# A change to a kernel

A Trainium2 kernel in Tile. Each change is traced through the code before it is run; then its result is given, and at the end why.

## The inputs

From the reference program:

~~~python
D_MODEL = 1024
BATCH = 1
SEQ = 1024
DEPTH = 1
CHUNK = 64
Q_BLOCK = 128
SB_HEADS = 8
SB_HEAD_DIM = 64
SB_WIDTH = SB_HEADS * SB_HEAD_DIM
DA_HEADS = 4
DA_HEAD_DIM = 64
DA_V_DIM = 2 * DA_HEAD_DIM
DA_QK_WIDTH = DA_HEADS * 2 * DA_HEAD_DIM
DA_V_WIDTH = DA_HEADS * DA_V_DIM
D_FF = 2816
N_SUB = 3
EPS = 1e-6
NEG = -1e30
IN_SIZES = (SB_WIDTH, SB_WIDTH, SB_WIDTH, DA_QK_WIDTH, DA_QK_WIDTH, DA_V_WIDTH, D_MODEL, D_MODEL)
IN_WIDTH = sum(IN_SIZES)
IN_SPLITS = tuple(int(v) for v in np.cumsum(IN_SIZES)[:-1])
kernel_name = "hybrid_stickbreak_diffattn_macaron_block"
_drawn_inputs = setup_inputs
def setup_inputs(seed: int = 0) -> dict:
    key = jax.random.key(seed)
    ks = jax.random.split(key, 24)
    f32 = jnp.float32
    def dense(k, shape, fan_in):
        return jax.random.normal(k, shape, f32) * fan_in ** -0.5
    L, D, F = DEPTH, D_MODEL, D_FF
    return {
        "x": jax.random.normal(ks[0], (BATCH, SEQ, D), f32),
        "c": jax.random.normal(ks[1], (BATCH, D), f32),
        "w_ada": dense(ks[2], (L, D, N_SUB * 3 * D), D),
        "b_ada": 0.01 * jax.random.normal(ks[3], (L, N_SUB * 3 * D), f32),
        "norm_pre": 1.0 + 0.05 * jax.random.normal(ks[4], (L, N_SUB, D), f32),
        "norm_post": 1.0 + 0.05 * jax.random.normal(ks[5], (L, N_SUB, D), f32),
        "ffn1_w_gate": dense(ks[6], (L, D, F), D),
        "ffn1_w_up": dense(ks[7], (L, D, F), D),
        "ffn1_w_down": dense(ks[8], (L, F, D), F),
        "w_in": dense(ks[9], (L, D, IN_WIDTH), D),
        "da_lambda_q1": 0.1 * jax.random.normal(ks[10], (L, DA_HEAD_DIM), f32),
        "da_lambda_k1": 0.1 * jax.random.normal(ks[11], (L, DA_HEAD_DIM), f32),
        "da_lambda_q2": 0.1 * jax.random.normal(ks[12], (L, DA_HEAD_DIM), f32),
        "da_lambda_k2": 0.1 * jax.random.normal(ks[13], (L, DA_HEAD_DIM), f32),
        "da_subln": 1.0 + 0.05 * jax.random.normal(ks[14], (L, DA_V_DIM), f32),
        "w_branch_sb": dense(ks[15], (L, SB_WIDTH, D), SB_WIDTH),
        "w_branch_da": dense(ks[16], (L, DA_V_WIDTH, D), DA_V_WIDTH),
        "w_out": dense(ks[17], (L, D, D), D),
        "ffn2_w_gate": dense(ks[18], (L, D, F), D),
        "ffn2_w_up": dense(ks[19], (L, D, F), D),
        "ffn2_w_down": dense(ks[20], (L, F, D), F),
    }
def setup_inputs(seed=0):
    import zlib
    import numpy as np
    out = dict(_drawn_inputs(seed))
    spreads = {}
    factors = {'b_ada': 3.752,
     'da_lambda_q1': 198.08,
     'da_subln': 3.326,
     'da_lambda_q2': 40.2,
     'da_lambda_k2': 8.0}
    for name, (base, spread) in spreads.items():
        noise = np.random.default_rng([zlib.crc32(name.encode()), seed]).standard_normal(out[name].shape)
        drawn = base * np.exp(spread * noise) if base else spread * noise
        out[name] = __import__('jax').numpy.asarray(drawn.astype(out[name].dtype))
    for name, factor in factors.items():
        out[name] = (out[name] * factor).astype(out[name].dtype)
    return out
~~~

## The kernel

This version passes the check below. Parts that the changes do not touch are left out, as marked.

~~~python
import math
from contextlib import ExitStack
import numpy as np
import concourse.bacc as bacc
import concourse.bass as bass
import concourse.tile as tile
from concourse import mybir
from concourse.bass_utils import run_bass_kernel_spmd
from concourse.masks import make_identity
F32 = mybir.dt.float32
F32R = mybir.dt.float32r
BF16 = mybir.dt.bfloat16
AF = mybir.ActivationFunctionType
ALU = mybir.AluOpType
PSUM = bass.MemoryType.PSUM
DRAM = bass.MemoryType.DRAM
P = 128
D = 1024
S = 1024
NK = D // P
NT = S // P
HALF = 512
DFF = 2816
NFF = DFF // P
EPS = 1e-6
NEG = -1e30
# ... lines 27 to 34 stand in the diff
    nc = tc.nc
    V, ACT, PE, POOL, SP = nc.vector, nc.scalar, nc.tensor, nc.gpsimd, nc.sync
    const = ctx.enter_context(tc.tile_pool(name="const", bufs=1))
# ... lines 38 to 43 stand in the diff
    ones = const.tile([P, P], F32, name="ones")
    V.memset(ones, 1.0)
    cT = const.tile([P, NK], F32, name="cT")
    SP.dma_start(cT, A["cT"])
    csil = const.tile([P, NK], F32, name="csil")
    ACT.activation(csil, cT, AF.Silu)
    badaT = const.tile([P, 72], F32, name="badaT")
    npreT = const.tile([P, 3 * NK], F32, name="npreT")
    eps = const.tile([P, 1], F32, name="eps")
# ... lines 53 to 56 left out
    h_dram = [dram.tile([NT, P, D], F32, name=f"h_dram{i}") for i in range(2)]
    def mod_acc(mp, j):
        acc = mp.tile([P, D], F32, name="macc", tag="row", bufs=ROWS)
        for k in range(NK):
            w = mp.tile([P, D], F32, name="wada", tag="row", bufs=ROWS)
# ... lines 62 to 64 left out
            else:
                V.scalar_tensor_tensor(acc, w, csil[:, k:k + 1], acc, ALU.mult, ALU.add)
            yield
        yield
        yield
        return acc
    def mod_col(mp, psum, j):
        acc = yield from mod_acc(mp, j)
        ps = psum.tile([P, HALF], F32, name="mps", tag="y")
        for k in range(NK):
            PE.matmul(ps[:, k:k + 1], acc[:, k * P:(k + 1) * P], ones[:, 0:1], start=True, stop=True)
        t = const.tile([P, NK], F32, name=f"modcol{j}")
        V.tensor_add(t, ps[:, :NK], badaT[:, j * NK:(j + 1) * NK])
        return t
    def mods(mp, psum, i):
        b = yield from mod_col(mp, psum, 3 * i)
        sc = yield from mod_col(mp, psum, 3 * i + 1)
        a = const.tile([P, NK], F32, name=f"acol{i}")
        V.scalar_tensor_tensor(a, sc, 1.0, npreT[:, i * NK:(i + 1) * NK], ALU.add, ALU.mult)
# ... lines 84 to 90 stand in the diff
        SP.dma_start(npr, A["npost"][i:i + 1, :].broadcast_to([P, D]))
        for n in range(2):
            sl = slice(n * HALF, (n + 1) * HALF)
            ps = psum.tile([P, HALF], F32, name="gps", tag="y")
# ... lines 95 to 105 stand in the diff
        SP.dma_start(raw, src)
        h = (pool or wpool).tile([P, D], F32R, name="wsH", tag=tag + "H", bufs=bufs)
        l = (pool or wpool).tile([P, D], F32R, name="wsL", tag=tag + "L", bufs=bufs)
        ACT.copy(h, raw)
        eng.tensor_sub(l, raw, h.bitcast(F32))
        return h, l
    def rstd_of(src, parts=1):
        junk = mpool.tile([P, D], BF16, name="junk", tag="junk", bufs=1)
        ss = mpool.tile([P, 2], F32, name="ss", tag="ss", bufs=4)
        w = D // parts
        for n in range(parts):
            ACT.activation(junk[:, n * w:(n + 1) * w], src[:, n * w:(n + 1) * w], AF.Square, scale=1.0 / 32.0, accum_out=ss[:, n:n + 1])
        if parts == 2:
            V.tensor_add(ss[:, 0:1], ss[:, 0:1], ss[:, 1:2])
        sq = mpool.tile([P, 1], F32, name="sq", tag="sq", bufs=4)
        ACT.activation(sq, ss[:, 0:1], AF.Sqrt, bias=eps)
        r = mpool.tile([P, 1], F32, name="rs", tag="rs", bufs=4)
# ... lines 123 to 129 stand in the diff
        if eng is ACT:
# ... lines 131 to 137 stand in the diff
        H, L = u_tile("H", k, half), u_tile("L", k, half)
        V.tensor_copy(H, u32)
        eng.tensor_sub(L, u32, H.bitcast(F32))
        U[k, half] = (H, L)
    def transposed(psum, hn, k, half, tag):
        ps = psum.tile([P, HALF], F32, name="tps", tag=tag)
        for q in range(4):
            PE.transpose(ps[:, q * P:(q + 1) * P], hn[4 * half + q][:, k * P:(k + 1) * P], ident)
        return ps
    def transpose_half(mp, psum, hn, half, ab, ks=range(NK), tag="gu", **kw):
        for k in ks:
            modulate(mp, transposed(psum, hn, k, half, tag), k, half, ab, **kw)
            yield
    def mm3(ps, pairs):
        n = len(pairs)
        for i, ((aH, aL), (bH, bL)) in enumerate(pairs):
            PE.matmul(ps, aH, bH, start=i == 0, stop=False)
            PE.matmul(ps, aH, bL, start=False, stop=False)
            PE.matmul(ps, aL, bH, start=False, stop=i == n - 1)
    def wproj(ps, w, half):
        H, L = w
        mm3(ps, [((H[:, k * P:(k + 1) * P], L[:, k * P:(k + 1) * P]), U[k, half]) for k in range(NK)])
    def post_norm_tile(y, g, res, dst, parts=1, tail=False):
        r = rstd_of(y, parts)
        cuts = [slice(0, HALF), slice(HALF, D)] if tail else [slice(0, D)]
        for c in cuts:
            V.scalar_tensor_tensor(y[:, c], y[:, c], r, g[:, c], ALU.mult, ALU.mult)
# ... lines 165 to 260 stand in the diff
    xt = []
# ... lines 262 to 268 stand in the diff
        SP.dma_start(npreT, A["npreT"])
        for t in range(4):
            pre_norm(xt[t], ACT)
# ... lines 272 to 282 stand in the diff
                    if kq == 0 and i == 0:
                        V.tensor_scalar_mul(m, w[:, i], cs)
# ... lines 285 to 304 stand in the diff
                load_x(t)
            ps = psum.tile([P, HALF], F32, name="mps0", tag="y")
            for i in range(4):
                PE.matmul(ps[:, i:i + 1], ms[cb][:, i * P:(i + 1) * P], ones[:, 0:1], start=True, stop=True)
            V.tensor_add(bcol[:, ks], ps[:, 0:2], badaT[:, ks])
# ... lines 310 to 334 stand in the diff
    yp.close()
def mixer(e):
    class N:
        pass
    n = N()
    n.__dict__.update(e)
    tc, nc, A, wpool, dram, U = n.tc, n.nc, n.A, n.wpool, n.dram, n.U
    V, ACT, PE, POOL, SP = nc.vector, nc.scalar, nc.tensor, nc.gpsimd, nc.sync
# ... lines 343 to 350 stand in the diff
                self.srcs = srcs
                self.order = (0, 1)
                self.w = None
                self.it = None
            def load(self):
                if self.w is None:
                    self.w = [split(s) for s in self.srcs]
            def step(self):
                if self.it is None:
                    self.load()
                    self.it = self.run()
                return next(self.it, self) is not self
            def product(self, ps, pairs):
                n = len(pairs)
                for i, ((aH, aL), (bH, bL)) in enumerate(pairs):
                    PE.matmul(ps, aH, bH, start=i == 0, stop=False)
                    yield
                    PE.matmul(ps, aH, bL, start=False, stop=False)
                    yield
                    PE.matmul(ps, aL, bH, start=False, stop=i == n - 1)
                    if i < n - 1:
                        yield
            def columns(self, half):
                ps = psum.tile([P, HALF], F32, name="pps", tag="gu")
                H, L = self.w[0]
# ... lines 376 to 381 left out
        class QJob(Job):
            def __init__(self, block, scale):
                super().__init__([A["win"][block]])
                self.scale = scale
            def half(self, half):
# ... lines 387 to 389 left out
                sl = slice(half * HALF, (half + 1) * HALF)
# ... lines 391 to 394 left out
        class KJob(Job):
            def __init__(self, block):
                super().__init__([A["win"][block]])
            def half(self, half):
                if half == 0:
                    self.out = (pa.tile([P, 2, S], F32R, name="kd", tag="kd", bufs=2),
                                pa.tile([P, 2, S], F32R, name="kl", tag="kl", bufs=2))
                kd, kl = self.out
                sl = slice(half * HALF, (half + 1) * HALF)
# ... lines 404 to 409 left out
        class GateJob(Job):
            def __init__(self, gi, c):
                super().__init__([A["win"][24 + gi * 8 + c]])
                self.dst = g_d[gi, c]
# ... lines 414 to 418 left out
        class VJob(Job):
            def __init__(self, branch, c):
                super().__init__([A["wv"][branch, c, kh] for kh in range(2)])
                self.sb = branch == 0
            def half(self, half):
# ... lines 424 to 426 left out
                for t in range(4 * half, 4 * half + 4):
                    ts = slice((t % 4) * P, (t % 4 + 1) * P)
                    ps = psum.tile([P, HALF], F32, name="vps", tag="z", bufs=3)[:, :256]
                    pairs = []
                    for k in range(NK):
                        uH, uL = U[k, half]
                        cs = slice((k % 4) * 256, (k % 4 + 1) * 256)
                        wH, wL = self.w[k // 4]
                        pairs.append(((uH[:, ts], uL[:, ts]), (wH[:, cs], wL[:, cs])))
                    yield from self.product(ps, pairs)
                    src = ps.rearrange("p (h d) -> p h d", d=HD) if self.sb else ps
                    H, L = (v[:, t, :, 0], v[:, t, :, 1]) if self.sb else (v[:, t, 0], v[:, t, 1])
# ... lines 439 to 445 left out
        keep = [False]
# ... lines 447 to 469 left out
        def pieces(qb):
            L = (qb + 1) * P
            return L, [(c0, min(c0 + HALF, L)) for c0 in range(0, L, HALF)]
        def av(w0, w1, j, fill):
            def transpose(g):
                ps = psum.tile([P, 2, 256], F32, name="trp", tag="tr", bufs=2)
                for i in range(2):
                    kb = 2 * g + i
                    ks = slice(kb * P, (kb + 1) * P)
                    if kb <= 2 * j:
                        PE.transpose(ps[:, i, :P], w0[:, ks], ident)
                    last_pe[0] = PE.transpose(ps[:, i, P:], w1[:, ks], ident)
                tH = mp.tile([P, 2, 256], F32R, name="tH", tag="tH", bufs=3)
                tL = mp.tile([P, 2, 256], F32R, name="tL", tag="tL", bufs=3)
                if g < j:
                    ACT.copy(tH, ps)
                    V.tensor_sub(tL, ps, tH.bitcast(F32))
                else:
                    ACT.copy(tH[:, 0], ps[:, 0])
                    V.tensor_sub(tL[:, 0], ps[:, 0], tH[:, 0].bitcast(F32))
                    ACT.copy(tH[:, 1, P:], ps[:, 1, P:])
                    V.tensor_sub(tL[:, 1, P:], ps[:, 1, P:], tH[:, 1, P:].bitcast(F32))
                return tH, tL
            nxt = transpose(0)
            mms = yield
            for g in range(j + 1):
                tH, tL = nxt
# ... lines 497 to 499 left out
                for i in range(2):
                    kb = 2 * g + i
                    last = kb == 2 * j + 1
                    qs = slice(P, 256) if last else slice(0, 256)
                    mms(0, kb, tH[:, i, qs], qs, kb == 0, False)
                for i in range(2):
                    kb = 2 * g + i
                    last = kb == 2 * j + 1
# ... lines 508 to 516 left out
        def sb_weights(hp, par, j, q, k, fill):
            ws = []
            for qb in (2 * j, 2 * j + 1):
                L, cuts = pieces(qb)
                be = mp.tile([P, S], F32, name="be", tag="wa", bufs=4)
# ... lines 522 to 544 left out
        def da_weights(h, j, q, k, fill):
            slope = 2.0 ** (-8.0 * (h + 1) / DA_HEADS)
            ws = []
            for qb in (2 * j, 2 * j + 1):
                L, cuts = pieces(qb)
# ... lines 550 to 568 left out
                r2 = mp.tile([P, 1], F32, name="r2", tag="r2", bufs=4)
# ... lines 570 to 608 left out
        first = [cur[0], cur[1], vjob]
        for job in first:
            job.load()
        half1 = n.pending(pa, psum, tag="tr", mtag="gt", bufs=2)
        for half in range(2):
            for job in first:
                for i, _ in enumerate(job.half(half)):
                    if half == 0 and job is vjob and i % 12 == 0:
                        next(half1, None)
# ... lines 618 to 624 stand in the diff
        SP.dma_start(mask_sb, A["mask_sb"])
        dist = mp.tile([P, S], F32, name="dist")
        SP.dma_start(dist, A["dist"])
        subT = mp.tile([P, 1], F32, name="subT")
        SP.dma_start(subT, A["subT"])
        subs = mp.tile([P, 1], F32, name="subs")
        V.tensor_scalar_mul(subs, subT, 1.0 - LAMBDA_INIT)
        lam = mp.tile([P, 1], F32, name="lam")
        e2 = []
        for i in range(2):
            lq = mp.tile([P, HD], F32, name=f"lq{i}", tag="lq", bufs=2)
            SP.dma_start(lq, A[f"lq{i + 1}"].broadcast_to([P, HD]))
            lk = mp.tile([P, HD], F32, name=f"lk{i}", tag="lk", bufs=2)
            SP.dma_start(lk, A[f"lk{i + 1}"].broadcast_to([P, HD]))
# ... lines 639 to 646 left out
        gates = [GateJob(g // 8, g % 8) for g in range(16)]
# ... lines 648 to 652 left out
        for u in range(8):
            sb = u < 4
            if u == 4:
                with tc.issue_after(last_act[0].ins):
                    load = ACT.add_instruction(mybir.InstLoadActFuncSet(
# ... lines 658 to 668 left out
            steps = [(par, j) for par in range(2) for j in range(NT // 2)] if sb else [(0, j) for j in range(NT // 2)]
# ... lines 670 to 679 left out
            for si, (par, j) in enumerate(steps):
                if carry is not None:
                    next(carry[0])
                if sb:
                    ws = sb_weights(u, par, j, q, k, fill)
                else:
                    ws = da_weights(u - 4, j, q, k, fill)
# ... lines 687 to 692 left out
                it = av(ws[0], ws[1], j, fill)
                if sb:
# ... lines 695 to 697 left out
            if u == 7:
                si = len(steps)
                next(carry[0])
                carry[1]()
            if nxt is not None:
                while any(x in jobs for x in nxt):
                    advance(1)
            cur = nxt
        while jobs:
# ... lines 707 to 713 stand in the diff
        for half in range(2):
            sl = slice(half * HALF, (half + 1) * HALF)
            ys = []
# ... lines 717 to 723 stand in the diff
                        ACT.copy(H, raw[:, i])
                        V.tensor_sub(L, raw[:, i], H.bitcast(F32))
                        row.append((H, L))
                ys.append(row)
            mT = []
            for c2 in range(NK // 2):
                wb = [split(A[w][c2]) for w in ("wbs", "wbd")]
                for ci in range(2):
                    c = 2 * c2 + ci
                    parts = []
                    for br in range(2):
                        wH, wL = wb[br]
                        gt = mp.tile([P, HALF], F32, name="gt2", tag="gt2", bufs=4)
                        SP.dma_start(gt, g_d[br, c, :, sl])
                        ACT.activation(gt, gt, AF.Sigmoid)
                        ps = psum.tile([P, HALF], F32, name="bps", tag="gu")
                        mm3(ps, [((wH[:, k * 256 + ci * P:k * 256 + (ci + 1) * P], wL[:, k * 256 + ci * P:k * 256 + (ci + 1) * P]),
# ... lines 741 to 750 left out
            for q in range(2):
                ns = slice(q * HALF, (q + 1) * HALF)
                wo = [split(A["wo"][q, kp], *((mp, "wx", 2) if q == 1 and kp < 2 else ())) for kp in range(4)]
                if (half, q) == (1, 1):
                    list(n.transpose_half(mp, psum, hn, 0, n.ab[2]))
                for t in range(4):
                    ts = slice(t * P, (t + 1) * P)
                    ps = psum.tile([P, HALF], F32, name="ops", tag="y")
                    mm3(ps, [((mT[k][0][:, ts], mT[k][1][:, ts]),
                              (wo[k // 2][0][:, (k % 2) * HALF:(k % 2 + 1) * HALF], wo[k // 2][1][:, (k % 2) * HALF:(k % 2 + 1) * HALF]))
                             for k in range(NK)])
                    ACT.copy(y[t][:, ns], ps)
                    if q == 1:
                        tt = 4 * half + t
                        res = mp.tile([P, D], F32, name="res2", tag="res2", bufs=2)
                        SP.dma_start(res, n.h_dram[0][tt])
                        n.post_norm_tile(y[t], grow, res, n.h_dram[1][tt])
                        if t > 0:
# ... lines 769 to 775 stand in the diff
    a["x"] = f(inp["x"].reshape(S, D))
    a["cT"] = f(inp["c"].reshape(NK, P).T)
    wa = inp["w_ada"][0]
    a["wada0"] = f(wa[:, :2 * D].reshape(4, 2, P, 2, 4, 256).transpose(4, 0, 2, 1, 3, 5).reshape(4, 4, P, 2, HALF))
    a["wada"] = f(wa[:, 2 * D:].reshape(NK, P, 7, D).transpose(2, 0, 1, 3))
    a["bada"] = f(inp["b_ada"].reshape(1, -1))
    a["badaT"] = f(inp["b_ada"].reshape(72, P).T)
    a["npreT"] = f(inp["norm_pre"].reshape(3 * NK, P).T)
    a["npost"] = f(inp["norm_post"][0])
    def cols(w, n):
# ... lines 786 to 794 stand in the diff
    a["wv"] = f(wv.reshape(2, 2, 4, P, 2, 256).transpose(0, 4, 1, 3, 2, 5).reshape(2, 2, 2, P, 1024))
    a["wbs"] = cols(inp["w_branch_sb"][0], 256)
    a["wbd"] = cols(inp["w_branch_da"][0], 256)
    a["wo"] = f(inp["w_out"][0].reshape(4, 2, P, 2, HALF).transpose(3, 0, 2, 1, 4).reshape(2, 4, P, D))
    a["lq1"], a["lk1"] = f(inp["da_lambda_q1"]), f(inp["da_lambda_k1"])
    a["lq2"], a["lk2"] = f(inp["da_lambda_q2"]), f(inp["da_lambda_k2"])
    a["subT"] = f(inp["da_subln"].reshape(P, 1))
    import ml_dtypes
    p, m = np.arange(P)[:, None], np.arange(P)[None, :]
    a["mask_sb"] = np.where(m < p, 0.0, NEG).astype(ml_dtypes.bfloat16)
    j = np.arange(S)[None, :] - (S - P)
# ... lines 806 to 808 left out
def kernel(**inputs):
    inp = {k: np.asarray(v) for k, v in inputs.items()}
    arrays = _layout(inp)
    nc = bacc.Bacc("TRN2", target_bir_lowering=False, num_devices=1, dynamic_dma_scratch_size=1024)
    A = {}
    for name, a in arrays.items():
        A[name] = nc.dram_tensor("in_" + name, a.shape, mybir.dt.from_np(a.dtype), kind="ExternalInput").ap()
# ... lines 816 to 821 left out
~~~

## The check

Each version is built for the chip and then run in the instruction-level simulator with its race detector on. The run must end, and the outputs must be finite and agree with the reference within bounds. A version can fail by a data race, a semaphore race, a deadlock, NaN or inf, wrong values, a read of memory that it has not written, or a refusal by the build. The simulator fills memory that was never written with NaN and refuses most reads of bytes that still belong to an earlier tile. Tile gives a tile its slot at its first write; tiles of one tag take their slots in the order in which the code first writes them, while other ready work may be reordered; a deadlock over slots is found when the kernel is built.

## Change 1, to the kernel above

~~~diff
--- before.py
+++ after.py
@@ -27,8 +27,11 @@
 DA_HEADS = 4
 HD = 64
 LAMBDA_INIT = 0.8 - 0.6 * math.exp(-0.3 * 0)
-FF_BLOCKS = [2] * 9 + [4]
+NPAIR = NFF // 2
 ROWS = 4
+QT = 12
+STG = 6
+SB = 6
 EXP_LN_TABLE = 6
 SCALE = 1.0 / math.sqrt(HD)
 def build(ctx, tc, A, out):
@@ -38,6 +41,7 @@
     dram = ctx.enter_context(tc.tile_pool(name="dram", bufs=1, space=DRAM))
     upool = ctx.enter_context(tc.tile_pool(name="upool", bufs=1))
     wpool = ctx.enter_context(tc.tile_pool(name="wpool", bufs=1))
+    extra = {}
     mpool = ctx.enter_context(tc.tile_pool(name="mpool", bufs=1))
     ident = const.tile([P, P], F32, name="ident")
     make_identity(nc, ident)
@@ -84,7 +88,7 @@
         ab[i] = a, b
     def mod_gate(mp, psum, i, resid):
         acc = yield from mod_acc(mp, 3 * i + 2)
-        g = mp.tile([P, D], F32, name=f"grow{i}", tag="row" if i == 1 else "grow", bufs=ROWS if i == 1 else 1)
+        g = mp.tile([P, D], F32, name=f"grow{i}", tag="row", bufs=ROWS)
         br = mp.tile([P, D], F32, name="br", tag="row", bufs=ROWS)
         SP.dma_start(br, A["bada"][0:1, (3 * i + 2) * D:(3 * i + 3) * D].broadcast_to([P, D]))
         npr = mp.tile([P, D], F32, name="npr", tag="row", bufs=ROWS)
@@ -95,11 +99,8 @@
             PE.matmul(ps, ones, acc[:, sl], start=True, stop=True)
             V.tensor_add(g[:, sl], ps, br[:, sl])
         V.scalar_tensor_tensor(g, g, resid, npr, ALU.mult, ALU.mult)
-        if i == 1:
-            gates[i] = dram.tile([P, D], F32, name="g_dram")
-            SP.dma_start(gates[i], g)
-        else:
-            gates[i] = g
+        gates[i] = dram.tile([P, D], F32, name=f"g_dram{i}")
+        SP.dma_start(gates[i], g)
     ab, gates = {}, {}
     def split(src, pool=None, tag="ws", bufs=4, eng=V):
         raw = wpool.tile([P, D], F32, name="raw", tag="raw", bufs=2)
@@ -123,7 +124,8 @@
         V.reciprocal(r, sq)
         return r
     def u_tile(c, k, half):
-        return upool.tile([P, HALF], F32R, name=f"u{c}{k}_{half}", tag=f"u{c}{k}_{half}")
+        pool = upool if half == 0 else extra["u1"]
+        return pool.tile([P, HALF], F32R, name=f"u{c}{k}_{half}", tag=f"u{c}{k}_{half}")
     U = {}
     def pre_norm(src, eng=V):
         r = rstd_of(src)
@@ -131,7 +133,7 @@
             ACT.mul(src, src, r)
         else:
             eng.tensor_scalar_mul(src, src, r)
-    def modulate(mp, ps, k, half, ab, mtag="sil", bufs=3, eng=V):
+    def modulate(mp, ps, k, half, ab, mtag="u32", bufs=3, eng=V):
         a, b = ab
         u32 = mp.tile([P, HALF], F32, name="u32", tag=mtag, bufs=bufs)
         ACT.activation(u32, ps, AF.Identity, bias=b[:, k:k + 1], scale=a[:, k:k + 1])
@@ -165,96 +167,258 @@
         for c in cuts:
             (V if c.start else POOL).tensor_add(y[:, c], y[:, c], res[:, c])
             SP.dma_start(dst[:, c], y[:, c])
-    def h_out(fp, pg, pu, h, half):
-        sl = slice(half * HALF, (half + 1) * HALF)
-        s = fp.tile([P, HALF], F32, name="sil", tag="sil", bufs=3)
-        ACT.activation(s, pg, AF.Silu)
-        V.tensor_mul(s, pu, s)
-        ACT.copy(h[0][:, sl], s)
-        V.tensor_sub(h[1][:, sl], s, h[0][:, sl].bitcast(F32))
-    def gate_up(fp, psum, ws, h, half, between=None):
-        ps = []
-        for w in ws:
-            ps.append(psum.tile([P, HALF], F32, name="pgu", tag="gu"))
-            if between is not None:
-                for _ in range(4):
-                    next(between, None)
-            wproj(ps[-1], w, half)
-        h_out(fp, ps[0], ps[1], h, half)
-    def start_half(fp, psum, weights, hts, pending):
-        ws = [weights(c) for c in range(len(hts))]
-        half1 = pending(fp, psum, tag="y")
-        for c, h in enumerate(hts):
-            gate_up(fp, psum, ws[c], h, 0, half1 if c else None)
-        list(half1)
-        return ws
-    def ffn(wg, wu, wd, start, pending, steps_fn, per_chunk, i, res_src, dst):
-        with tc.tile_pool(name="ffn", bufs=1, side="left") as fp, tc.tile_pool(name="ffn_ps", bufs=4, space=PSUM) as psum:
-            steps = steps_fn(fp, psum)
-            yacc = [None] * NT
-            c0 = 0
-            def h_tiles():
-                return (fp.tile([P, S], F32R, name="hH", tag="hH", bufs=4),
-                        fp.tile([P, S], F32R, name="hL", tag="hL", bufs=4))
-            for bi, nb in enumerate(FF_BLOCKS):
-                last = bi == len(FF_BLOCKS) - 1
-                hts = []
-                if bi == 0:
-                    hts = [h_tiles() for c in range(nb)]
-                    ws = start(fp, psum, lambda c, **kw: (split(A[wg][c], **kw), split(A[wu][c], **kw)), hts, pending)
-                    for c in range(nb):
-                        gate_up(fp, psum, ws[c], hts[c], 1)
-                else:
-                    for c in range(c0, c0 + nb):
-                        ws = split(A[wg][c]), split(A[wu][c])
-                        hts.append(h_tiles())
-                        for half in range(2):
-                            gate_up(fp, psum, ws, hts[-1], half)
-                        for _ in range(per_chunk):
+    def halves(pool, src, tag, bufs, w=HALF):
+        h = pool.tile([P, w], F32R, name=tag + "H", tag=tag + "H", bufs=bufs)
+        l = pool.tile([P, w], F32R, name=tag + "L", tag=tag + "L", bufs=bufs)
+        n = src.shape[1]
+        h, l = h[:, :n], l[:, :n]
+        ACT.copy(h, src)
+        V.tensor_sub(l, src, h.bitcast(F32))
+        return h, l
+    def half1_blocks(tp, fp, psum, hn, abi, tag):
+        a, b = abi
+        for j in range(NK // 2):
+            x = []
+            for k in (j, j + 4):
+                t = fp.tile([P, HALF], F32, name="b2", tag="q", bufs=QT)
+                ACT.activation(t, transposed(psum, hn, k, 1, tag), AF.Identity, bias=b[:, k:k + 1], scale=a[:, k:k + 1])
+                x.append(t)
+            b12, b22 = x
+            H11, L11 = (t.bitcast(F32) for t in U[j, 0])
+            H21, L21 = (t.bitcast(F32) for t in U[j + 4, 0])
+            def tile(n):
+                return fp.tile([P, HALF], F32, name=n, tag="q", bufs=QT)
+            def put(n, t):
+                TB[n, j] = halves(tp, t, f"{n}_{j}", 1)
+            t1, t2, t3 = tile("t1"), tile("t2"), tile("t3")
+            POOL.tensor_sub(t1, b12, H11)
+            V.tensor_sub(t1, t1, L11)
+            V.tensor_sub(t2, b22, t1)
+            put("T2", t2)
+            put("T1", t1)
+            POOL.tensor_sub(t3, b22, b12)
+            put("T3", t3)
+            put("B22", b22)
+            t4 = tile("t4")
+            POOL.tensor_sub(t4, H21, t2)
+            V.tensor_add(t4, t4, L21)
+            put("T4", t4)
+            yield
+    TB = {}
+    def first_half(n, j):
+        return U[j, 0] if n == "B11" else U[j + 4, 0]
+    def product(ps, w, bs, first):
+        H, L = w
+        for k in range(4):
+            ks = slice(k * P, (k + 1) * P)
+            bH, bL = bs(k)
+            PE.matmul(ps, H[:, ks], bH, start=first and k == 0, stop=False, skip_group_check=not first)
+            PE.matmul(ps, H[:, ks], bL, start=False, stop=False, skip_group_check=not first)
+            PE.matmul(ps, L[:, ks], bH, start=False, stop=k == 3, skip_group_check=not first)
+    class Matrix:
+        def __init__(self, fp, psum, src, gate):
+            self.fp, self.psum, self.src, self.gate = fp, psum, src, gate
+            self.c = {}
+        def load(self, eng=V):
+            wH, wL = self.raw_halves(self.src[:, 0:2])
+            self.w = {"A11": (wH[:, :HALF], wL[:, :HALF]), "A12": (wH[:, HALF:], wL[:, HALF:])}
+        def raw_halves(self, src):
+            raw = wpool.tile([P, 2, HALF], F32, name="raw", tag="raw", bufs=2)
+            SP.dma_start(raw, src)
+            self.r1 = raw
+            return halves(wpool, raw.rearrange("p a b -> p (a b)"), "ws", 4, D)
+        def load2(self, late, eng, again):
+            r1 = self.r1
+            if again:
+                r1 = wpool.tile([P, 2, HALF], F32, name="raw", tag="raw", bufs=2)
+                SP.dma_start(r1, self.src[:, 0:2])
+            r2 = self.fp.tile([P, 2, HALF], F32, name="raw2", tag="raw2", bufs=2)
+            SP.dma_start(r2, self.src[:, 2:4])
+            s21 = late.tile([P, 2, HALF], F32, name="s21", tag="s", bufs=4)
+            s34 = late.tile([P, 2, HALF], F32, name="s34", tag="s", bufs=4)
+            eng[0].tensor_add(s21[:, 1], r2[:, 0], r2[:, 1])
+            eng[1].tensor_sub(s21[:, 0], s21[:, 1], r1[:, 0])
+            H, L = halves(wpool, s21.rearrange("p a b -> p (a b)"), "ws", 4, D)
+            self.w["S2"], self.w["S1"] = (H[:, :HALF], L[:, :HALF]), (H[:, HALF:], L[:, HALF:])
+            eng[2].tensor_sub(s34[:, 0], r1[:, 0], r2[:, 0])
+            eng[3].tensor_sub(s34[:, 1], r1[:, 1], s21[:, 0])
+            H, L = halves(wpool, s34.rearrange("p a b -> p (a b)"), "ws", 4, D)
+            self.w["S3"], self.w["S4"] = (H[:, :HALF], L[:, :HALF]), (H[:, HALF:], L[:, HALF:])
+            H, L = halves(wpool, r2[:, 1], "ws", 4, D)
+            self.w["A22"] = H, L
+        def q(self):
+            return self.fp.tile([P, HALF], F32, name="q", tag="q", bufs=QT)
+        def out(self, n, src):
+            if self.gate is None:
+                t = src if n != "C21" else self.q()
+                ACT.activation(t, src, AF.Silu)
+            else:
+                t = self.gate.c[n]
+                V.tensor_mul(t, src, t)
+            self.c[n] = t
+        def start(self, p1=product, p2=product):
+            self.bank = self.psum.tile([P, HALF], F32, name="bank", tag="pa", bufs=4)
+            p1(self.bank, self.w["A11"], lambda k: first_half("B11", k), True)
+            c11 = self.q()
+            ACT.copy(c11, self.bank)
+            b = self.psum.tile([P, HALF], F32, name="bank2", tag="pb", bufs=2)
+            p2(b, self.w["A12"], lambda k: first_half("B21", k), True)
+            V.tensor_add(c11, b, c11)
+            self.out("C11", c11)
+        def rest(self):
+            A, w = self.bank, self.w
+            product(A, w["S2"], lambda k: TB["T2", k], False)
+            c12 = self.q()
+            ACT.copy(c12, A)
+            b = self.psum.tile([P, HALF], F32, name="bank2", tag="pb", bufs=2)
+            product(b, w["S1"], lambda k: TB["T1", k], True)
+            c22 = self.q()
+            ACT.copy(c22, b)
+            product(A, w["S3"], lambda k: TB["T3", k], False)
+            V.tensor_add(c22, A, c22)
+            self.out("C22", c22)
+            product(b, w["S4"], lambda k: TB["B22", k], False)
+            V.tensor_add(c12, b, c12)
+            self.out("C12", c12)
+            product(A, w["A22"], lambda k: TB["T4", k], False)
+            self.out("C21", A)
+    def hidden(late, c, hs, hd):
+        a11, a12, a21, a22 = hs["C11"], hs["C21"], hs["C12"], hs["C22"]
+        s21 = late.tile([P, 2, HALF], F32, name="s21", tag="s", bufs=4)
+        s34 = late.tile([P, 2, HALF], F32, name="s34", tag="s", bufs=4)
+        V.tensor_add(s21[:, 1], a21, a22)
+        V.tensor_sub(s21[:, 0], s21[:, 1], a11)
+        POOL.tensor_sub(s34[:, 0], a11, a21)
+        POOL.tensor_sub(s34[:, 1], a12, s21[:, 0])
+        for n, t in (("A11", a11), ("A12", a12), ("A22", a22), ("S2", s21[:, 0]), ("S1", s21[:, 1]), ("S3", s34[:, 0]), ("S4", s34[:, 1])):
+            hd[n, c] = dram.tile([P, HALF], F32, name=f"hd_{n}_{c}_{len(hidden_n)}")
+            SP.dma_start(hd[n, c], t)
+        hidden_n.append(c)
+    hidden_n = []
+    def ffn(wg, wu, wd, start, pending, steps_fn, per_pair, i, res_src, dst):
+        hd = {}
+        with tc.tile_pool(name="ffa", bufs=1, side="left", reuse_waits="tile") as fp, \
+                tc.tile_pool(name="ffa_ps", bufs=2, space=PSUM, reuse_waits="tile") as psum:
+            mats = {}
+            def pair(c):
+                g = Matrix(fp, psum, A[wg][c], None)
+                mats[c] = g, Matrix(fp, psum, A[wu][c], g)
+                return mats[c]
+            start(fp, psum, [pair(c) for c in range(2)])
+            with tc.tile_pool(name="fft", bufs=1, side="left", reuse_waits="tile") as tp:
+                list(pending(tp, fp, psum, tag="y"))
+                yp.close()
+                with tc.tile_pool(name="late", bufs=1, side="right", reuse_waits="tile") as late:
+                    steps = steps_fn(late, psum)
+                    for c in range(NPAIR):
+                        for m in mats[c] if c < 2 else pair(c):
+                            if c >= 2:
+                                m.load()
+                                m.start()
+                            m.load2(late, (POOL, V, V, POOL) if m.gate is None else (V, V, V, POOL), c < 2)
+                            m.rest()
+                        hidden(late, c, mats[c][1].c, hd)
+                        for _ in range(per_pair):
                             next(steps, None)
-                dws = []
-                for i_, c in enumerate(range(c0, c0 + nb)):
-                    dws.append(split(A[wd][c]) if i_ < 2 else split(A[wd][c], fp, "dw", 2))
-                c0 += nb
-                if last:
                     for _ in steps:
                         pass
-                res = {}
-                def load_res(t):
-                    if last and t < NT:
-                        res[t] = fp.tile([P, D], F32, name="res", tag="row", bufs=ROWS)
-                        SP.dma_start(res[t], res_src(t))
-                for t in range(3):
-                    load_res(t)
-                for t in range(NT):
-                    ts = slice(t * P, (t + 1) * P)
-                    load_res(t + 3)
-                    if bi == 0:
-                        yacc[t] = y_tile(t)
-                    for n in range(2):
-                        ns = slice(n * HALF, (n + 1) * HALF)
-                        py = psum.tile([P, HALF], F32, name="py", tag="y")
-                        mm3(py, [((hH[:, ts], hL[:, ts]), (dH[:, ns], dL[:, ns])) for (hH, hL), (dH, dL) in zip(hts, dws)])
-                        if bi == 0:
-                            ACT.copy(yacc[t][:, ns], py)
-                        else:
-                            V.tensor_add(yacc[t][:, ns], py, yacc[t][:, ns])
-                    if last:
-                        tail = i == 2 and t >= NT - 2
-                        post_norm_tile(yacc[t], gates[i], res[t], dst(t), 2 if tail else 1, tail)
-                        if i + 1 in ab:
-                            if t > 0:
-                                pre_norm(yacc[t - 1])
-                            if t > 4:
-                                list(transpose_half(fp, psum, yacc, 0, ab[i + 1], range(3 * (t - 5), min(NK, 3 * (t - 4)))))
+        open_y()
+        with tc.tile_pool(name="ffb", bufs=1, side="left", reuse_waits="tile") as fp, \
+                tc.tile_pool(name="ffb_ps", bufs=4, space=PSUM, reuse_waits="tile") as psum:
+            grow = fp.tile([P, D], F32, name="grow", tag="grow")
+            SP.dma_start(grow, gates[i])
+            td = {}
+            B = {"B11": 0, "B12": 1, "B21": 2, "B22": 3}
+            def raw(n, c):
+                t = fp.tile([P, HALF], F32, name="stg", tag="stg", bufs=STG)
+                if n in B:
+                    SP.dma_start(t, A[wd][c][:, B[n]])
+                else:
+                    SP.dma_start(t, td[n, c] if n[0] == "T" else hd[n, c])
+                return t
+            def keep(n, c, t):
+                td[n, c] = dram.tile([P, HALF], F32, name=f"td_{n}_{c}_{i}")
+                SP.dma_start(td[n, c], t)
+            def ahead(p, c, t):
+                if p == 0:
+                    u, v = raw("B22", c), raw("B12", c)
+                    V.tensor_sub(u, u, v)
+                    keep("T3", c, u)
+                elif p == 1:
+                    u, v = raw("T3", c), raw("B11", c)
+                    V.tensor_add(u, u, v)
+                    keep("T2", c, u)
+                elif p == 2:
+                    u, v = raw("B12", c), raw("B11", c)
+                    V.tensor_sub(u, u, v)
+                    keep("T1", c, u)
+                elif p == 3:
+                    u, v = raw("B21", c), raw("T2", c)
+                    V.tensor_sub(u, u, v)
+                    keep("T4", c, u)
+            def mm(ps, s, t, ts, first, last, check):
+                (sH, sL), (tH, tL) = s, t
+                PE.matmul(ps, sH[:, ts], tH, start=first, stop=False, skip_group_check=not check)
+                PE.matmul(ps, sH[:, ts], tL, start=False, stop=False, skip_group_check=not check)
+                PE.matmul(ps, sL[:, ts], tH, start=False, stop=last, skip_group_check=not check)
+            y = [y_tile(t) for t in range(NT)]
+            d0, d1 = slice(0, HALF), slice(HALF, D)
+            banks = {}
+            def finish(t):
+                res = fp.tile([P, D], F32, name="res", tag="res", bufs=2)
+                SP.dma_start(res, res_src(t))
+                tail = i == 2 and t >= NT - 2
+                post_norm_tile(y[t], grow, res, dst(t), 2 if tail else 1, tail)
+                if i + 1 in ab:
+                    pre_norm(y[t])
+            for p, (sn, tn, bk) in enumerate((("A11", "B11", "A"), ("A12", "B21", "B"), ("S2", "T2", "A"), ("S1", "T1", "B"),
+                                              ("S4", "B22", "B"), ("S3", "T3", "A"), ("A22", "T4", "A"))):
+                if p in (0, 1, 3):
+                    banks[bk] = [psum.tile([P, HALF], F32, name="bank" + bk, tag="p" + bk) for _ in range(4)]
+                bank = banks[bk]
+                fresh = p in (0, 1, 3)
+                if p < 6:
+                    for c in range(NPAIR):
+                        s, t = halves(fp, raw(sn, c), "sb", SB), halves(fp, raw(tn, c), "tb", NPAIR)
+                        ahead(p, c, t)
+                        for m in range(4):
+                            mm(bank[m], s, t, slice(m * P, (m + 1) * P), fresh and c == 0, c == NPAIR - 1, fresh)
+                else:
+                    ts = []
+                    for h in range(2):
+                        for c in range(NPAIR):
+                            r = raw(sn, c)
+                            s = halves(fp, r[:, h * 256:(h + 1) * 256], "sb", SB, 256)
+                            if h == 0:
+                                ts.append(halves(fp, raw(tn, c), "tb", NPAIR))
+                            for m in range(2):
+                                mm(bank[2 * h + m], s, ts[c], slice(m * P, (m + 1) * P), False, c == NPAIR - 1, False)
+                        for m in (2 * h, 2 * h + 1):
+                            ACT.copy(y[4 + m][:, d0], bank[m])
+                            finish(4 + m)
+                for m in range(4):
+                    if p == 0:
+                        ACT.copy(y[m][:, d0], bank[m])
+                    elif p == 1:
+                        V.tensor_add(y[m][:, d0], bank[m], y[m][:, d0])
+                    elif p == 2:
+                        ACT.copy(y[m][:, d1], bank[m])
+                    elif p == 3:
+                        ACT.copy(y[4 + m][:, d1], bank[m])
+                    elif p == 4:
+                        V.tensor_add(y[m][:, d1], bank[m], y[m][:, d1])
+                        finish(m)
+                    elif p == 5:
+                        V.tensor_add(y[4 + m][:, d1], bank[m], y[4 + m][:, d1])
+                if p == 5 and i + 1 in ab:
+                    list(transpose_half(fp, psum, y, 0, ab[i + 1], tag="pB", mtag="u32"))
             if i + 1 not in ab:
                 return
-            pre_norm(yacc[NT - 1])
-            return lambda mp, psum, **kw: transpose_half(mp, psum, yacc, 1, ab[i + 1], **kw)
+            return lambda mp, psum, **kw: transpose_half(mp, psum, y, 1, ab[i + 1], **kw)
     yp = ExitStack()
     ypool = []
     def open_y():
-        ypool[:] = [yp.enter_context(tc.tile_pool(name="ypool", bufs=1, side="right"))]
+        ypool[:] = [yp.enter_context(tc.tile_pool(name="ypool", bufs=1, side="right", reuse_waits="tile"))]
     def y_tile(t):
         return ypool[0].tile([P, D], F32, name=f"y{t}", tag=f"y{t}")
     open_y()
@@ -262,7 +426,10 @@
     def load_x(t):
         xt.append(y_tile(t))
         SP.dma_start(xt[t], A["x"][t * P:(t + 1) * P, :])
-    def start0(fp, psum, weights, hts, pending):
+    def start0(fp, psum, pairs):
+        with tc.tile_pool(name="ff0", bufs=1, side="left", reuse_waits="tile") as sp:
+            start0_(sp, fp, psum, pairs)
+    def start0_(sp, fp, psum, pairs):
         for t in range(4):
             load_x(t)
         SP.dma_start(badaT, A["badaT"])
@@ -272,11 +439,11 @@
         acol = const.tile([P, NK], F32, name="acol0")
         bcol = const.tile([P, NK], F32, name="bcol0")
         ab[0] = acol, bcol
-        ws, acc = [], []
+        mats = [m for pr in pairs for m in pr]
         def matvec(cb):
-            m = fp.tile([P, HALF], F32, name="m0", tag="sil", bufs=3)
+            m = sp.tile([P, HALF], F32, name="m0", tag="m0", bufs=3)
             for kq in range(4):
-                w = fp.tile([P, 2, HALF], F32, name="w0", tag="row", bufs=ROWS)
+                w = sp.tile([P, 2, HALF], F32, name="w0", tag="row", bufs=ROWS)
                 SP.dma_start(w, A["wada0"][cb, kq])
                 for i in range(2):
                     cs = csil[:, 2 * kq + i:2 * kq + i + 1]
@@ -285,20 +452,12 @@
                     else:
                         V.scalar_tensor_tensor(m, w[:, i], cs, m, ALU.mult, ALU.add)
             return m
-        def product(c, k0, k1):
-            for k in range(k0, k1):
-                uH, uL = U[k, 0]
-                kc = slice(k * P, (k + 1) * P)
-                for ps, (H, L) in zip(acc[c], ws[c]):
-                    PE.matmul(ps, H[:, kc], uH, start=k == 0, stop=False)
-                    PE.matmul(ps, H[:, kc], uL, start=False, stop=False)
-                    PE.matmul(ps, L[:, kc], uH, start=False, stop=k == NK - 1)
         ms = [matvec(0)]
         for cb in range(4):
             ks = slice(2 * cb, 2 * cb + 2)
             if cb < 2:
-                ws.append(weights(cb, eng=POOL))
-                acc.append([psum.tile([P, HALF], F32, name="p0", tag="gu") for _ in range(2)])
+                for m in mats[2 * cb:2 * cb + 2]:
+                    m.load()
             if cb < 3:
                 ms.append(matvec(cb + 1))
             for t in ((4,), (5,), (6, 7), ())[cb]:
@@ -310,25 +469,23 @@
             V.tensor_add(acol[:, ks], ps[:, 2:4], badaT[:, NK + 2 * cb:NK + 2 * cb + 2])
             V.scalar_tensor_tensor(acol[:, ks], acol[:, ks], 1.0, npreT[:, ks], ALU.add, ALU.mult)
             for k in (2 * cb, 2 * cb + 1):
-                modulate(fp, transposed(psum, xt, k, 0, "y"), k, 0, ab[0], eng=V if cb == 3 else POOL)
+                modulate(sp, transposed(psum, xt, k, 0, "y"), k, 0, ab[0], mtag="u32", eng=V if cb == 3 else POOL)
             for t in ((), (4,), (5,), (6, 7))[cb]:
                 pre_norm(xt[t])
-            product(0, 2 * cb, 2 * cb + 2)
-            if cb > 1:
-                product(1, 2 * cb - 4 if cb == 2 else 2 * cb - 2, 2 * cb)
-        product(1, NK - 2, NK)
-        for c, h in enumerate(hts):
-            h_out(fp, acc[c][0], acc[c][1], h, 0)
-        list(pending(fp, psum, tag="y"))
-        return ws
-    def pending0(fp, psum, **kw):
-        return transpose_half(fp, psum, xt, 1, ab[0], **kw)
+        for m in mats:
+            m.start()
+    def start_half(fp, psum, pairs):
+        for m in [m for pr in pairs for m in pr]:
+            m.load()
+            m.start()
+    def pending0(tp, fp, psum, tag):
+        return half1_blocks(tp, fp, psum, xt, ab[0], tag)
     def steps1(fp, psum):
         yield from mod_gate(fp, psum, 0, 0.5)
         yield from mods(fp, psum, 1)
         yield from mod_gate(fp, psum, 1, 1.0)
         yield from mods(fp, psum, 2)
-    pending = ffn("wg1", "wu1", "wd1", start0, pending0, steps1, 3, 0, lambda t: A["x"][t * P:(t + 1) * P, :], lambda t: h_dram[0][t])
+    pending = ffn("wg1", "wu1", "wd1", start0, pending0, steps1, 6, 0, lambda t: A["x"][t * P:(t + 1) * P, :], lambda t: h_dram[0][t])
     pending = mixer(locals())
     ffn("wg2", "wu2", "wd2", start_half, pending, lambda fp, psum: mod_gate(fp, psum, 2, 0.5), 1, 2, lambda t: h_dram[1][t],
         lambda t: out[t * P:(t + 1) * P, :])
@@ -343,8 +500,10 @@
     split, mm3, wproj, ident = n.split, n.mm3, n.wproj, n.ident
     g_d = dram.tile([2, NK, P, S], F32, name="g_d")
     y_d = dram.tile([2, 2, 2, P, 2, HALF], F32, name="y_d")
-    stack = ExitStack()
-    with tc.tile_pool(name="mixa", bufs=1, side="left") as pa, tc.tile_pool(name="mix_ps", bufs=2, space=PSUM) as psum, stack:
+    stack0, stack = ExitStack(), ExitStack()
+    n.extra["u1"] = stack0.enter_context(tc.tile_pool(name="u1", bufs=1, side="left", reuse_waits="tile"))
+    with tc.tile_pool(name="mixa", bufs=1, side="left", reuse_waits="tile") as pa, \
+            tc.tile_pool(name="mix_ps", bufs=2, space=PSUM, reuse_waits="tile") as psum, stack:
         lo, hi = slice(0, HD), slice(HD, P)
         class Job:
             def __init__(self, srcs):
@@ -618,7 +777,7 @@
             if half == 0:
                 list(half1)
         n.yp.close()
-        mp = stack.enter_context(tc.tile_pool(name="mixb", bufs=1, side="right"))
+        mp = stack.enter_context(tc.tile_pool(name="mixb", bufs=1, side="right", reuse_waits="tile"))
         identb = mp.tile([P, P], BF16, name="identb")
         V.tensor_copy(identb, ident)
         mask_sb = mp.tile([P, P], BF16, name="mask_sb")
@@ -707,7 +866,8 @@
             advance(1)
         order.close()
     n.open_y()
-    with tc.tile_pool(name="mrg", bufs=1, side="left") as mp, tc.tile_pool(name="mrg_ps", bufs=4, space=PSUM) as psum:
+    with stack0, tc.tile_pool(name="mrg", bufs=1, side="left", reuse_waits="tile") as mp, \
+            tc.tile_pool(name="mrg_ps", bufs=4, space=PSUM, reuse_waits="tile") as psum:
         hn = []
         grow = mp.tile([P, D], F32, name="grow1", tag="grow")
         SP.dma_start(grow, n.gates[1])
@@ -717,7 +877,7 @@
             for br in range(2):
                 row = []
                 for kp in range(2):
-                    raw = wpool.tile([P, 2, HALF], F32, name="raw", tag="raw", bufs=2)
+                    raw = mp.tile([P, 2, HALF], F32, name="yraw", tag="yraw", bufs=2)
                     SP.dma_start(raw, y_d[br, half, kp])
                     for i in range(2):
                         H, L = n.u_tile("H", br * 4 + kp * 2 + i, 1), n.u_tile("L", br * 4 + kp * 2 + i, 1)
@@ -769,7 +929,7 @@
                             n.pre_norm(y[t - 1])
             n.pre_norm(y[3])
             hn += y
-        return lambda mp, psum, **kw: n.transpose_half(mp, psum, hn, 1, n.ab[2], **kw)
+        return lambda tp, fp, psum, tag: n.half1_blocks(tp, fp, psum, hn, n.ab[2], tag)
 def _layout(inp):
     f = lambda a: np.ascontiguousarray(a)
     a = {}
@@ -786,9 +946,11 @@
         k, m = w.shape
         return f(w.reshape(k // P, P, m // n, n).transpose(2, 1, 0, 3).reshape(m // n, P, (k // P) * n))
     for i in (1, 2):
-        a[f"wg{i}"] = cols(inp[f"ffn{i}_w_gate"][0], P)
-        a[f"wu{i}"] = cols(inp[f"ffn{i}_w_up"][0], P)
-        a[f"wd{i}"] = f(inp[f"ffn{i}_w_down"][0].reshape(NFF, P, D))
+        for n, w in (("wg", "gate"), ("wu", "up")):
+            x = cols(inp[f"ffn{i}_w_{w}"][0], P).reshape(2, NPAIR, P, 2, HALF)
+            a[f"{n}{i}"] = f(x.transpose(1, 2, 0, 3, 4).reshape(NPAIR, P, 4, HALF))
+        x = inp[f"ffn{i}_w_down"][0].reshape(2, NPAIR, P, 2, HALF)
+        a[f"wd{i}"] = f(x.transpose(1, 2, 0, 3, 4).reshape(NPAIR, P, 4, HALF))
     win = inp["w_in"][0]
     a["win"] = cols(win, P)
     wv = np.stack([win[:, 1024:1536], win[:, 2560:3072]])
~~~

### Trace

1. Inventory, in diff order.
- Constants: `FF_BLOCKS` goes; `NPAIR`=11, `QT`=12, `STG`=6, `SB`=6 arrive.
- `extra` dict; `grow` moves to tag "row"; every gate goes to DRAM `g_dram{i}`.
- `u_tile` half 1 comes from `extra["u1"]`; `modulate` default tag becomes "u32".
- The FFN is replaced by `halves`, `half1_blocks`, `Matrix`, `hidden`, and a two-phase `ffn` (pools ffa, fft, late, ffb; PSUM tags pa, pb, y, then pA, pB).
- `start0` uses pool ff0; `start_half` and `pending0` are rewritten; `steps1` takes 6 steps per pair.
- Mixer: pool u1 on `stack0`, tag "yraw", new returned lambda.
- `_layout`: wg, wu, wd become [11, 128, 4, 512].

2. Layout. `cols(...)` gives (22,128,1024), reshaped to (2,11,P,2,512) and transposed to (c,P,out block,k block,512). Indices 0..3 are A11, A12, A21, A22. `load` takes 0:2 and `load2` takes 2:4, which agrees. For wd the axes after P are (ff block, d half), so 0..3 are B11, B12, B21, B22, matching `B = {"B11": 0, "B12": 1, "B21": 2, "B22": 3}`.

3. Algebra of the first phase. S1=A21+A22, S2=S1-A11, S3=A11-A21, S4=A12-S2. In `half1_blocks` T1=B12-B11, T2=B22-T1, T3=B22-B12, T4=B21-T2. Bank A holds P1, then U2=P1+S2T2 (copied to c12), then U3=U2+S3T3, then U3+A22(B21-T2), which is C21. Bank b holds P5=S1T1 (copied to c22), then P5+S4B22. So c22=U3+P5 and c12=U2+P5+S4B22. All four equal the true blocks, and the T4 sign is absorbed.

4. Second phase. Tokens are rows, so A12 must be the second ff block for token half 0, which is C21: `a11, a12, a21, a22 = hs["C11"], hs["C21"], hs["C12"], hs["C22"]` has it. Passes: p0 A=P1 to y[m] d0; p1 B=P2 added; p2 A=U2 to y[m] d1; p3 B=P5 to y[4+m] d1; p4 B gains S4B22 and is added to y[m] d1; p5 A=U3 added to y[4+m] d1; p6 A gains A22·T4 and goes to y[4+m] d0. Correct. The T operands: T3 is kept in p0 and read in p1; T2=T3+B11 is kept in p1 and used in p2; T1 is kept in p2 and used in p3; T4 is kept in p3 and used in p6. Each DRAM tile is written before it is read.

5. Does continuing a bank after reading it lose the sum? The Trainium skill's PSUM page says a matmul without first_mm adds where the bit is set, that ACT and DVE accesses leave bits alone, and that first_mm clears only its own 2 KiB bank. Bank A gets start only in P1; `product(A, ..., False)` has start false throughout. Transposes and fresh b tiles use other banks. Reads between passes are ordered with later PE writes by tile dependencies. Closed.

6. PSUM count. ffa_ps: pa 4 + pb 2 + y 2 = 8. Four early matrices hold all four pa banks until their `rest`; pair 2 takes a bank only after pair 0 has finished. ffb_ps: pA 4 + pB 4 = 8; p3 takes pB again after p1's adds, and the transposes at p5 take pB after p4's adds. Neither exceeds eight.

7. Could slots lock? Tag q: after the starts, gate0.C11 and gate1.C11 live. One block j adds b12, b22, t1..t4, making 8 of 12. In pair 0: 4 gate tiles, 1 from gate1, 2 temporaries, making 7. Tag ws, 4 slots: four loads, four starts, then three per `load2`, all read in that matrix's `rest`. Tag raw, 2 slots: for c>=2 `r1` survives from `load` to `load2` with no other raw written between; for c<2 `again` reloads. Tag s: two per matrix of 4.

8. More slots. Tag row in `mod_gate`: acc, br, npr, g are exactly 4, and each w is dead before br. In ffb, tb has 11 slots and p6 holds exactly 11 in `ts`; h=1 writes no tb. Tag sb gets 256 columns in p6 under the same maximum size. stg has 6 and at most a few are live. No cycle appears.

9. SBUF in bytes at the peak (ffa+fft+late): const about 1760; upool 16×2048=32768; wpool 8192+32768=40960; mpool 2048+384=2432; ffa 24576+8192=32768; fft 5 names×4×2×2048=81920; late 16384+16384=32768. Sum 225376. The memory has 229376 and the kernel asks for 1024 of DMA scratch, leaving 228352, so it fits by about 2976. With ypool in place of late the size is the same. ff0 is 28 KiB, below fft. ffb is about 98 KiB, total near 206 KiB.

10. mrg gains yraw 8192 bytes. Its visible tags are gt2, res2, grow, wx, mT and u32, while some allocation lines are left out, so its total cannot be formed. This remains a risk.

11. Lifetimes across pools. xt is read last in `half1_blocks`, then `yp.close()`, then late on the right. late closes before `open_y()`. The residual is refetched from `A["x"]` or h_dram. In the mixer, u1 is entered before mixa and closes after mrg, so the left stack nests. `extra["u1"]` is set before the pending half 1 transposes write it. ff0 closes before fft opens.

12. Order inside ffb. `finish(m)` at p4 has y[m] d0 (p1) and d1 (p4); `finish(4+m)` at p6 has d1 (p5) and d0 (p6). Half 0 transposes at p5 read y[0..3], already normed. `ab[1]` is complete because the steps are drained in the first phase. `gates[i]` is written there too, before grow loads it.

13. Engine legality. The POOL operands in `load2`, `hidden` and `half1_blocks` are all SBUF. `V.tensor_add(c22, A, c22)` and `V.tensor_mul(t, src, t)` have one PSUM input. GpSimd never touches PSUM, and each bank write is a matmul of 512 columns.

14. Precision: each T or S is split again into two F32R parts with three products, and the subtractions add only a few fp32 roundings.

15. Weighing. No step reaches a failure. The riskiest new access is the resumed bank A, closed by start false and by per-bank clearing. What stays open is the space in mrg and the tight ffa peak. The forecast is a pass.

Verdict before the run: it passes the check (chance of passing: 76 in 100).

### Result

The version passed the check. It also gave the right result on a Trainium2 chip.

## Why change 1 passed

A near version deadlocked:

~~~text
DeadlockException: Deadlock detected!
Tile raw_222 (needed by I-223, InstDMACopy from kernel.py::227) is waiting for a slot of tag 'raw' (without tag= or offset=, a tile's tag is its name) of pool 'wpool' (bufs=2); all of that tag's slots are held by raw_161, raw_167.
Tile tps_565 (needed by I-566, InstMatmult from kernel.py::147) is waiting for a slot of tag 'y' of pool 'ffa_ps' (bufs=2); all of that tag's slots are held by tps_521, tps_528.
Tile raw2_920 (needed by I-921, InstDMACopy from kernel.py::233) is waiting for a slot of tag 'raw2' (without tag= or offset=, a tile's tag is its name) of pool 'ffa' (bufs=2); all of that tag's slots are held by raw2_700, raw2_791.
[cut]
~~~

From that version to this one:

~~~diff
--- before.py
+++ after.py
@@ -228,6 +228,9 @@
             self.r1 = raw
             return halves(wpool, raw.rearrange("p a b -> p (a b)"), "ws", 4, D)
-        def load2(self, late, eng):
+        def load2(self, late, eng, again):
             r1 = self.r1
+            if again:
+                r1 = wpool.tile([P, 2, HALF], F32, name="raw", tag="raw", bufs=2)
+                SP.dma_start(r1, self.src[:, 0:2])
             r2 = self.fp.tile([P, 2, HALF], F32, name="raw2", tag="raw2", bufs=2)
             SP.dma_start(r2, self.src[:, 2:4])
@@ -313,5 +316,5 @@
                                 m.load()
                                 m.start()
-                            m.load2(late, (POOL, V, V, POOL) if m.gate is None else (V, V, V, POOL))
+                            m.load2(late, (POOL, V, V, POOL) if m.gate is None else (V, V, V, POOL), c < 2)
                             m.rest()
                         hidden(late, c, mats[c][1].c, hd)
~~~

The weakest place was tag "raw" of `wpool`, with two slots. `load` calls `raw_halves`, which stores `self.r1 = raw`, and `load2` reads `r1` for `eng[1].tensor_sub(s21[:, 0], s21[:, 1], r1[:, 0])` and for S3 and S4. `start0_` and `start_half` load four matrices before the first `load2`. In the near version every raw tile therefore stays live until its late read, so the third load can get no slot. The message says so: raw_222 waits while raw_161 and raw_167 hold both slots. That these are the first two matrices' tiles is likely, since it names no matrix. The waits for tps_565 and raw2_920 are likely consequences.

The passing version gives `c < 2` as `again`. `load2` then takes a new raw tile and repeats the DMA of `self.src[:, 0:2]`, so an early tile is last read by its own `halves`. For c >= 2, `m.load()`, `m.start()` and `m.load2` follow one another with no other raw tile between, so one slot serves.

The deciding rule is that same-tag tiles are first written in code order, as the check's text states, and that a slot is freed only after its tile's last access, here a read; the message shows such held slots. The resumed banks hold by the PSUM page's accumulation rule.

The trace in hindsight. Step 7 decided it: "for c<2 `again` reloads", together with the absence of another raw tile between `load` and `load2` for c >= 2. Its other counts hold: 8 and 7 of 12 in tag q, three ws pairs of 4. It leaves out the two "s" tiles that `hidden` takes per pair; these are released likewise.

Step 13 is false in "each bank write is a matmul of 512 columns": `PE.matmul(ps[:, i:i + 1], ...)` writes one column, and each `PE.transpose` writes 128. Nothing rested on it.

Step 9 recounts to 225376 bytes, 2976 under 228352. Its const figure is an estimate, and some const lines are left out. Step 10 left the mrg total open for the same reason; the pass settles that both fit. Its list of visible tags is wrong in "mT": the printed code shows only the list `mT = []`, and the tag of its tiles is in lines left out.

To carry over. When a change keeps a staged tile for a later read, count how many such tiles are first written before the first late read and compare that with the tag's `bufs`, taking early-started items apart from the steady loop.
